# A change to a kernel

A Trainium2 kernel in Tile. Each change is traced through the code before it is run; then its result is given, and at the end why.

## The inputs

From the reference program:

~~~python
D_MODEL = 1024
BATCH = 1
SEQ = 1024
DEPTH = 1
DEC_BATCH = 8
DEC_SEQ = 8
PAST_LEN = 512
PAGE_SIZE = 128
N_BRANCH = 4
MIX_W = D_MODEL // 4
SB_HEADS = 4
SB_HD = MIX_W // SB_HEADS
SB_BLOCK = 128
SB_BIAS_INIT = -7.0
CONV_W = 3
RW_HD = 64
RW_HEADS = MIX_W // RW_HD
RW_DECAY_LORA = 32
RW_A_LORA = 32
RW_G_LORA = 64
RW_COLS = 3 * MIX_W + RW_DECAY_LORA + RW_A_LORA + RW_G_LORA
RW_GN_EPS = 64e-5
CHUNK = 128
SGU_GROUPS = 4
SGU_GD = MIX_W // SGU_GROUPS
N_MEM = 256
X_HEADS = 4
X_HD = D_MODEL // X_HEADS
D_FF = 4 * D_MODEL
ALPHA = (2 * DEPTH) ** 0.25
BETA = (8 * DEPTH) ** -0.25
LN_EPS = 1e-5
OFF_B = 3 * MIX_W
OFF_C = 6 * MIX_W
OFF_D = OFF_C + RW_COLS
IN_COLS = OFF_D + 2 * MIX_W
kernel_name = 'stickbreak_conv_rwkv7_sgu_hybrid_step'
~~~

The reference program's inputs, by name, type and shape:

~~~text
x_prompt: float32 [1, 1024, 1024]
x_sample: float32 [8, 8, 1024]
mem_prompt: float32 [1, 256, 1024]
cache_k: float32 [1, 40, 128, 4, 64]
cache_v: float32 [1, 40, 128, 4, 64]
page_table: int32 [8, 4]
cache_mem_k: float32 [1, 8, 256, 4, 256]
cache_mem_v: float32 [1, 8, 256, 4, 256]
state_conv: float32 [1, 8, 2, 256]
state_wkv: float32 [1, 8, 4, 64, 64]
state_shift: float32 [1, 8, 896]
w_in: float32 [1, 1024, 2944]
sb_bias: float32 [1, 4]
w_gate: float32 [1, 1024, 4096]
b_gate: float32 [1, 4096]
w_branch: float32 [1, 4, 256, 1024]
w_o: float32 [1, 1024, 1024]
conv_w: float32 [1, 3, 256]
rw_mu: float32 [1, 896]
rw_w0: float32 [1, 256]
rw_w2: float32 [1, 32, 256]
rw_a0: float32 [1, 256]
rw_a2: float32 [1, 32, 256]
rw_g2: float32 [1, 64, 256]
rw_kk: float32 [1, 256]
rw_ka: float32 [1, 256]
rw_rk: float32 [1, 4, 64]
rw_gn_g: float32 [1, 256]
rw_gn_b: float32 [1, 256]
sgu_ln_g: float32 [1, 256]
sgu_ln_b: float32 [1, 256]
sgu_ws: float32 [1, 4, 128, 128]
sgu_b: float32 [1, 4, 128]
w_mq: float32 [1, 1024, 1024]
w_mk: float32 [1, 1024, 1024]
w_mv: float32 [1, 1024, 1024]
w_mo: float32 [1, 1024, 1024]
w_up: float32 [1, 1024, 4096]
w_down: float32 [1, 4096, 1024]
ln1_g: float32 [1, 1024]
ln1_b: float32 [1, 1024]
ln2_g: float32 [1, 1024]
ln2_b: float32 [1, 1024]
ln3_g: float32 [1, 1024]
ln3_b: float32 [1, 1024]
~~~

## The kernel

This version passes the check below. Parts that the changes do not touch are left out, as marked.

~~~python
from contextlib import ExitStack
import numpy as np
import concourse.bass as bass
import concourse.tile as tile
from concourse import mybir
F32 = mybir.dt.float32
F32R = mybir.dt.float32r
I32 = mybir.dt.int32
AF = mybir.ActivationFunctionType
ALU = mybir.AluOpType
AX = mybir.AxisListType
PSUM = bass.MemoryType.PSUM
DRAM = bass.MemoryType.DRAM
T = 1088
NP = 1024
CH = ((0, 384), (384, 384), (768, 320))
DEC = float(np.exp(-0.5))
ALPHA = float(2.0 ** 0.25)
C_BG, C_CONV, C_MU, C_W0, C_A0, C_KK, C_KA, C_RK, C_GNG, C_GNB, C_SB = 0, 32, 38, 45, 47, 49, 51, 53, 55, 57, 59
NVEC = 63
CTEMPS = 7
ABUFS = 4
EARLY, LATE = (1, 3), (2, 0)
HR = (slice(0, 64), slice(64, 128))
def sv(a, x):
    return a.rearrange("p (s x) -> p s x", x=x)
MEM0, MEM1, MEM2 = 2, 0, 2
UNITS = dict(first=8, pre=1, blk=1, u1=1, u2=0, uw=0, chain=1, chain2=0, smp=1, norm=1, d0=1, d1=1, zp=1, zo=1, ysp=1, z=1, wt=0)
class Kern:
    def __init__(self, ctx, tc, I, O, dbg=None):
        self.ctx, self.tc, self.nc, self.I, self.O, self.dbg = ctx, tc, tc.nc, I, O, dbg
        self.wk2 = False
    def pool(self, name, bufs=1, **kw):
        if kw.get("space") is not DRAM:
            kw["reuse_waits"] = "tile"
        return self.tc.tile_pool(name=name, bufs=bufs, **kw)
    def g(self, name, shape=None, pool=None, dtype=F32):
        return (pool or self.gp).tile(shape or [128, 1152], dtype, name=name, tag="g")
    def mm_ps(self, name="mm"):
        self.mmi += 1
        return self.mmp[self.mmi % len(self.mmp)].tile([128, 512], F32, name=name, tag="mm")
    def wk_ps(self, name="wk", tag="wk"):
        return self.psw.tile([128, 512], F32, name=name, tag=tag, bufs=2 if tag == "wk" and self.wk2 else None)
    def act_tables(self, *after):
        ld = self.nc.scalar.preload_act_table_set("natural_log_exp_and_others")
        for a in after:
            self.tc.add_manual_dep(ld.ins, a.ins.name, mybir.DependencyInfo(mybir.DependencyClass.NoSync, mybir.DependencyReason.DATA),
                                   reason="the functions before it are in another set")
    def split_w(self, src, eng=None, pool=None):
# ... lines 50 to 52 left out
        else:
            self.wi += 1
            ph, pl = self.wp[self.wi % len(self.wp)]
        raw = self.wraw.tile([128, 1024], F32, name="wraw", tag="raw")
        nc.sync.dma_start(raw, src)
        hi = ph.tile([128, 1024], F32R, name="whi", tag="hi")
        lo = pl.tile([128, 1024], F32R, name="wlo", tag="lo")
        nc.scalar.copy(hi, raw)
        (eng or self.lo_eng).tensor_sub(lo, raw, hi.bitcast(F32))
        return hi, lo
    def gemm_b(self, ps, n, w, x, kts=8, first=True, last=True):
        nc = self.nc
        steps = []
        for kt in range(kts):
            (wh, wl), (xh, xl) = w(kt), x(kt)
            steps += [(wh, xh), (wh, xl), (wl, xh)]
        for i, (a, b) in enumerate(steps):
            nc.tensor.matmul(ps[:, :n], a, b, start=first and i == 0, stop=last and i == len(steps) - 1)
    def gemm_a(self, ps, n, t, act, w, kts=8):
        nc = self.nc
        steps = []
        for kt in range(kts):
            ah, al = act(kt, t)
            wh, wl = w(kt)
            steps += [(ah, wh), (ah, wl)] if t == 8 else [(ah, wh), (al, wh), (ah, wl)]
        for i, (a, b) in enumerate(steps):
            nc.tensor.matmul(ps[:, :n], a, b, start=i == 0, stop=i == len(steps) - 1)
    @staticmethod
    def chunk_act(hi, lo):
        def f(kt, t):
            c, o = (2, 256) if t == 8 else (t // 3, (t % 3) * 128)
            return hi[c][:, kt, o:o + 128], (None if t == 8 else lo[c][:, kt, o:o + 128])
        return f
    def split_act(self, ps, hi, lo, c, kt, off, n):
        nc = self.nc
        nc.scalar.copy(hi[c][:, kt, off:off + n], ps)
        nc.vector.tensor_sub(lo[c][:, kt, off:off + n], ps, hi[c][:, kt, off:off + n].bitcast(F32))
        e = off + n
        if c == 2 and e == 320:
            nc.vector.tensor_copy(hi[2][:, kt, 320:384], lo[2][:, kt, 256:320].bitcast(F32))
    def run(self):
        tc, nc, I, O = self.tc, self.nc, self.I, self.O
# ... lines 95 to 98 left out
        self.wraw = ctx.enter_context(self.pool("wraw", 2))
# ... lines 100 to 102 left out
        ident = self.ident = const.tile([128, 128], F32, name="ident")
        vec = self.vec = const.tile([128, NVEC], F32, name="vec")
        eps = self.eps = const.tile([128, 4], F32, name="eps")
# ... lines 106 to 113 left out
        self.hC = self.dr.tile([128, 7, 1097], F32, name="hC")
        self.hD = self.dr.tile([128, 9, 512], F32, name="hD")
        self.qk = self.dr.tile([4, 128, T], F32, name="qk")
        self.vA = self.dr.tile([2, 128, 1152], F32, name="vA")
        self.br = [self.dr.tile([2, 128, T], F32, name=f"br{i}") for i in range(4)]
        self.early = {i: self.dr.tile([8, 128, T], F32, name=f"gate{i}") for i in EARLY}
        self.mkv = self.dr.tile([2, 128, 2048], F32, name="mkv")
        self.bonus = self.dr.tile([128, 2, T], F32, name="bonus")
        self.x1d = self.dr.tile([9, 128, 1024], F32, name="x1d")
# ... lines 123 to 126 left out
        cc = s_c.enter_context(self.pool("cC", side="right"))
        self.psw = s_c.enter_context(self.pool("psc", 1, space=PSUM))
        self.psa = s_c.enter_context(self.pool("psa", 1, space=PSUM))
        self.wk2 = True
        self.h_c(cc)
        self.units = self.fillers()
        self.branch_c(cc)
        self.wk2 = False
        s_c.close()
        s_a = ExitStack()
# ... lines 137 to 139 left out
        self.psw = s_a.enter_context(self.pool("psA", 1, space=PSUM))
# ... lines 141 to 143 left out
        self.ab = s_a.enter_context(self.pool("aslots", ABUFS, side="right"))
# ... lines 145 to 154 left out
        self.psw = s_m.enter_context(self.pool("psg", 3, space=PSUM))
# ... lines 156 to 159 left out
        self.psw = ctx.enter_context(self.pool("psw2", 4, space=PSUM))
        self.rest(act, w)
    def fill(self, step):
        for _ in range(UNITS[step] if step else 1000):
            if next(self.units, None) is None:
                break
    def fillers(self):
# ... lines 167 to 170 left out
        with self.pool("early", 4) as ep:
# ... lines 172 to 176 left out
            for i in EARLY:
                for u in self.gate_early(ep, i):
                    yield u
                    k += 1
                    if k > MEM1 and k % MEM2 == 0 and next(mem, None):
                        yield 1
    def load_x(self, c):
        nc, I = self.nc, self.I
        n = CH[c][1]
        for k in range(8):
            rv = self.ct("xraw").rearrange("p r n -> p (r n)")[:, :n]
            nc.sync.dma_start(rv, I[f"x{c}"][:, k, :])
            nc.scalar.copy(self.xhi[c][:, k, :n], rv)
            nc.vector.tensor_sub(self.xlo[c][:, k, :n], rv, self.xhi[c][:, k, :n].bitcast(F32))
        if c == 2:
            nc.vector.tensor_copy(self.xhi[2][:, :, 320:384], self.xlo[2][:, :, 256:320].bitcast(F32))
    def h_tile(self, src, chunks=(0, 1, 2), w=None):
        hi, lo = w or self.split_w(src)
        for c in chunks:
            c0, n = CH[c]
            ps = self.mm_ps()
            self.gemm_b(ps, n, lambda kt: (hi[:, kt * 128:kt * 128 + 128], lo[:, kt * 128:kt * 128 + 128]),
                        lambda kt: (self.xhi[c][:, kt, :n], self.xlo[c][:, kt, :n]))
            yield c, c0, n, ps
    def h_a(self):
        nc, I, O = self.nc, self.I, self.O
        for m in range(4):
            st = self.g("stA", pool=self.db)
            for c, c0, n, ps in self.h_tile(I["w_in"][7 + m]):
                nc.scalar.copy(st[:, c0:c0 + n], ps[:, :n])
                if c < 2:
                    yield 1
            if m < 2:
                nc.gpsimd.dma_start(self.qk[m], st[:, :T])
            else:
                nc.gpsimd.dma_start(self.qk[m], st[:, :T])
                nc.gpsimd.dma_start(O["kT"][m - 2], st[:, :T])
            yield 1
        w = [self.split_w(I["w_v"][j]) for j in range(2)]
        wv = lambda kt: tuple(a[:, (kt % 4) * 256:(kt % 4) * 256 + 256] for a in w[kt // 4])
        st = [self.g("stv", [128, 9, 128], self.db) for _ in range(2)]
        for t in range(9):
# ... lines 219 to 228 left out
            if t < 8:
                yield 1
        for pr in range(2):
            nc.gpsimd.dma_start(self.vA[pr], st[pr].rearrange("p a b -> p (a b)"))
            nc.gpsimd.dma_start(O["v"][pr], st[pr].rearrange("p a b -> p (a b)"))
        yield 1
    def sb_chunk(self, ps, w, bias, carry, mask):
        nc = self.nc
        z, e = (self.ab.tile([128, 512], F32, name=x, tag=x) for x in ("z", "e"))
        nc.scalar.activation(z[:, :w], ps, AF.Identity, scale=0.125, bias=bias)
        nc.vector.tensor_scalar(e[:, :w], z[:, :w], 40.0, None, op0=ALU.min)
        if mask:
            mo, mw, m, neg = mask
            nc.gpsimd.tensor_add(z[:, mo:mo + mw], z[:, mo:mo + mw], neg)
        nc.scalar.activation(e[:, :w], e[:, :w], AF.Exp)
        nc.scalar.activation(e[:, :w], e[:, :w], AF.Ln, bias=self.eps[:, 2:3])
        nc.vector.tensor_max(e[:, :w], z[:, :w], e[:, :w])
        if mask:
            nc.vector.tensor_mul(e[:, mo:mo + mw], e[:, mo:mo + mw], m)
        rev = e[:, :w][:, ::-1]
        nc.vector.tensor_tensor_scan(rev, rev, rev, carry if carry is not None else 0.0, op0=ALU.add, op1=ALU.max)
        nc.vector.tensor_sub(z[:, :w], z[:, :w], e[:, :w])
        nc.scalar.activation(z[:, :w], z[:, :w], AF.Exp)
        return z, e
    def branch_a(self, ca):
        nc, I = self.nc, self.I
        am = ca.tile([128, 518], F32, name="am")
        nc.sync.dma_start(am, I["amask"])
        pt = ca.tile([128, 40], I32, name="pt")
        nc.sync.dma_start(pt, I["page_table"])
        ptf = ca.tile([128, 40], F32, name="ptf")
        nc.vector.tensor_copy(ptf, pt)
        nc.vector.tensor_scalar(ptf[:, 0:32], ptf[:, 0:32], 128.0, am[:, 512:513], op0=ALU.mult, op1=ALU.add)
        nc.vector.tensor_scalar(ptf[:, 32:40], ptf[:, 32:40], 32.0, am[:, 513:514], op0=ALU.mult, op1=ALU.add)
        rows = pt
        nc.vector.tensor_copy(rows, ptf)
        own = []
        for pr in range(2):
            qs = ca.tile([128, 64], F32, name="qs", tag="qs", bufs=2)
            nc.sync.dma_start(qs, self.qk[pr][:, NP:T])
            qb = ca.tile([128, 4, 4, 16], F32, name=f"qb{pr}")
# ... lines 270 to 273 left out
            kv = ca.tile([128, 192], F32, name=f"kv{pr}")
            nc.sync.dma_start(kv[:, 0:64], self.qk[2 + pr][:, NP:T])
            nc.sync.dma_start(kv[0:64, 64:192], self.vA[pr][0:64, NP:1152])
            qc = ca.tile([128, 8, 16], F32, name=f"qc{pr}")
            for par in range(2):
                nc.vector.tensor_copy(qc[:, par::2, :], qb[:, :, 3 * par, :])
            own.append((qb, kv, qc.rearrange("p s r -> p (s r)")))
        bias = ca.tile([128, 1], F32, name="sbb")
        nc.vector.tensor_mul(bias, self.vec[:, C_SB:C_SB + 1], am[:, 514:515])
        for h in range(1, 4):
            nc.vector.scalar_tensor_tensor(bias, self.vec[:, C_SB + h:C_SB + h + 1], am[:, 514 + h:515 + h], bias, op0=ALU.mult, op1=ALU.add)
        wP = ca.tile([128, 4, 8, 2, 16], F32, name="wP")
        for pr in range(2):
            if pr == 0:
                nc.gpsimd.memset(wP, 0.0)
            self.sample_a(pr, own, bias, am, rows, wP)
            kT, v = self.gp.tile([128, NP], F32, name="kT", tag="kT"), self.gp.tile([128, 8, 128], F32, name="v", tag="v")
            nc.sync.dma_start(kT, self.qk[2 + pr][:, 0:NP])
            nc.sync.dma_start(v.rearrange("p a b -> p (a b)"), self.vA[pr][:, 0:NP])
            for i4 in range(2):
                qT = self.gp.tile([128, 512], F32, name="qT", tag="qT")
                nc.sync.dma_start(qT, self.qk[pr][:, i4 * 512:i4 * 512 + 512])
                yo = self.ab.tile([128, 4, 128], F32, name="yo", tag="yo", bufs=1)
                for i in range(4 * i4, 4 * i4 + 4):
                    n = (i + 1) * 128
                    yps = self.wk_ps("yps", "y")
                    carry = [None, None]
                    for o in range(i // 4 * 512, -1, -512):
                        w = min(512, n - o)
                        zps = [self.psw.tile([128, 512], F32, name="z", tag="z", bufs=1) for _ in range(2)]
                        for hh in range(2):
                            nc.tensor.matmul(zps[hh][:, :w], qT[HR[hh], i % 4 * 128:i % 4 * 128 + 128], kT[HR[hh], o:o + w], start=True, stop=True)
                        for hh in range(2):
                            wt, S = self.sb_chunk(zps[hh][:, :w], w, self.vec[:, C_SB + 2 * pr + hh:C_SB + 2 * pr + hh + 1], carry[hh],
                                                  (i * 128 - o, 128, am[:, 0:128], am[:, 128:256]) if carry[hh] is None else None)
                            first, carry[hh] = carry[hh] is None, S[:, 0:1]
                            self.fill("z")
                            wT = self.ab.tile([128, 4, 128], F32, name="wT", tag="wT")
                            ps = self.transpose_sb([wt[:, j * 128:j * 128 + 128] for j in range(w // 128)])
                            nc.vector.tensor_copy(wT[:, :w // 128, :], ps[:, :w].rearrange("p (j q) -> p j q", q=128))
                            self.fill("wt")
                            for j in range(w // 128):
                                nc.tensor.matmul(yps[:, HR[hh]], wT[:, j, :], v[:, o // 128 + j, HR[hh]], start=first and hh == 0 and j == 0,
                                                 stop=o == 0 and hh == 1 and j == w // 128 - 1)
                    nc.vector.tensor_copy(yo[:, i % 4, :], yps[:, 0:128])
                yT = self.ab.tile([128, 512], F32, name="wT", tag="wT")
                nc.vector.tensor_copy(yT, self.transpose_sb([yo[:, j, :] for j in range(4)]))
                nc.gpsimd.dma_start(self.br[0][pr, :, i4 * 512:i4 * 512 + 512], yT)
    def transpose_sb(self, blocks):
        ps = self.psw.tile([128, 512], F32, name="wtp", tag="wtp", bufs=1)
        for j, b in enumerate(blocks):
            self.nc.tensor.transpose(ps[:b.shape[-1], j * 128:j * 128 + 128], b, self.ident)
        return ps
    def gather(self, t, src, rows, j):
        self.nc.gpsimd.indirect_dma_start(t, None, src, bass.IndirectOffsetOnAxis(ap=rows[:, j:j + 1], axis=0))
    def sample_a(self, s4, own, bias, am, rows, wP):
        nc, I = self.nc, self.I
        zp = self.psw.tile([128, 512], F32, name="zp", tag="d", bufs=1)
        q32 = lambda pr, s: own[pr][0][:, 2 * s4 + s // 2, 2 * (s % 2):2 * (s % 2) + 2, :].rearrange("p a b -> p (a b)")
        for p in range(2):
            for j in range(4):
                k2 = self.ab.tile([128, 512], F32, name="kp", tag="wT")
                for s in (2 * p, 2 * p + 1):
                    kp = k2[:, 256 * (s % 2):256 * (s % 2) + 256]
                    self.gather(kp, I["kpages"], rows, 16 * s4 + 4 * s + j)
                    for pr in range(2):
                        r = 64 * pr + 32 * p
                        nc.tensor.matmul(zp[r:r + 32, 128 * j:128 * j + 128], q32(pr, s), kp[:, 128 * pr:128 * pr + 128],
                                         start=s % 2 == 0, stop=s % 2 == 1)
                if j % 2:
                    self.fill("zp")
        zo = self.wk_ps("zo", "y")
        for pr in range(2):
            nc.tensor.matmul(zo[64 * pr:64 * pr + 64, 0:64], own[pr][2][:, 64 * s4:64 * s4 + 64], own[pr][1][:, 0:64], start=True, stop=True)
        m0 = 256 + 128 * s4
        wo, S = self.sb_chunk(zo[:, 0:64], 64, bias, None, (0, 64, am[:, m0:m0 + 64], am[:, m0 + 64:m0 + 128]))
        wp, _ = self.sb_chunk(zp, 512, bias, S[:, 0:1], None)
        self.fill("zo")
        ps = self.transpose_sb([wp[:, u::4] for u in range(4)])
        src = ps.rearrange("p (a s r) -> p a s r", s=2, r=16)
        dst = wP.rearrange("p u a s r -> p (u a) s r").rearrange("p (c t) s r -> p c (t s) r", t=2)
        for par in range(2):
            nc.vector.tensor_copy(dst[:, :, 3 * par, :], src[:, :, par, :])
        wTo = self.ab.tile([64, 128], F32, name="wTo", tag="yos", bufs=2)
        nc.vector.tensor_copy(wTo, self.transpose_sb([wo[:, 0:64]])[0:64, 0:128])
        y = self.psw.tile([128, 512], F32, name="ysp", tag="d", bufs=1)
        for pr in range(2):
            nc.tensor.matmul(y[64 * pr:64 * pr + 64, 0:128], wTo[:, 64 * pr:64 * pr + 64], own[pr][1][0:64, 64:192], start=True, stop=False)
        for s in range(4):
            vp = self.ab.tile([128, 4, 256], F32, name="vp", tag="vp", bufs=2)
            self.gather(vp.rearrange("p u f -> p (u f)"), I["vpages"], rows, 32 + 4 * s4 + s)
            self.fill("ysp")
            for u in range(4):
                for pr in range(2):
                    r = 64 * pr + 32 * (s // 2)
                    nc.tensor.matmul(y[r:r + 32, 0:128], wP[:, u, 4 * pr + s].rearrange("p a b -> p (a b)"), vp[:, u, 128 * pr:128 * pr + 128],
                                     start=False, stop=s % 2 == 1 and u == 3)
        ys = self.ab.tile([128, 128], F32, name="ys", tag="yos", bufs=2)
        nc.vector.tensor_copy(ys, y[:, 0:128])
        ps = self.transpose_sb([ys])
        yo = self.ab.tile([128, 64], F32, name="yos", tag="yos", bufs=2)
        for hh in range(2):
            nc.vector.tensor_copy(sv(yo[HR[hh]], 8), ps[HR[hh], 0:128].rearrange("p (s h q) -> p s h q", h=2, q=8)[:, :, hh, :])
        nc.gpsimd.dma_start(self.br[0][:, :, NP + 32 * s4:NP + 32 * s4 + 32].rearrange("r p n -> p r n"), yo.rearrange("p (r n) -> p r n", r=2))
    def branch_b(self):
        nc, I, O, db = self.nc, self.I, self.O, self.db
        for pr in range(2):
            col = lambda j: self.vec[:, C_CONV + 2 * j + pr:C_CONV + 2 * j + pr + 1]
            zp = self.g("zp", pool=db)
            smp = zp[:, 1026:1106].rearrange("p (s x) -> p s x", x=10)
            nc.vector.memset(zp[:, 0:2], 0.0)
            stc = self.sm.tile([128, 16], F32, name="stc", tag="stc")
            nc.sync.dma_start(stc, I["conv0"][pr])
            nc.vector.tensor_copy(smp[:, :, 0:2], stc.rearrange("p (s x) -> p s x", x=2))
            gc = self.g("gc", pool=db)
            for c, c0, n, ps in self.h_tile(I["w_in"][11 + 2 + pr]):
                nc.scalar.copy(gc[:, c0:c0 + n], ps[:, :n])
                yield 1
            for c, c0, n, ps in self.h_tile(I["w_in"][11 + 4 + pr]):
                m = min(n, NP - c0)
                nc.vector.tensor_mul(zp[:, 2 + c0:2 + c0 + m], gc[:, c0:c0 + m], ps[:, :m])
                if m < n:
                    nc.vector.tensor_mul(smp[:, :, 2:10], gc[:, NP:T].rearrange("p (s x) -> p s x", x=8),
                                         ps[:, m:n].rearrange("p (s x) -> p s x", x=8))
                yield 1
            cv = self.sm.tile([128, 9, 2], F32, name="cv", tag="cv")
            nc.vector.tensor_copy(cv[:, 0, :], zp[:, 1024:1026])
            nc.vector.tensor_copy(cv[:, 1:9, :], smp[:, :, 8:10])
            nc.gpsimd.dma_start(O["conv"][pr], cv.rearrange("p a b -> p (a b)"))
            y = self.g("yconv", pool=db)
            nc.vector.tensor_scalar(y[:, :1104], zp[:, 0:1104], col(0), None, op0=ALU.mult)
            for j in (1, 2):
                nc.vector.scalar_tensor_tensor(y[:, :1104], zp[:, j:j + 1104], col(j), y[:, :1104], op0=ALU.mult, op1=ALU.add)
            for c, c0, n, ps in self.h_tile(I["w_in"][11 + pr]):
                m = min(n, NP - c0)
# ... lines 409 to 413 left out
                if c < 2:
                    yield 1
            nc.gpsimd.dma_start(self.br[1][pr], gc[:, :T])
            yield 1
    def h_d(self):
        nc, I = self.nc, self.I
        for half in range(2):
            w = [self.split_w(I["w_d"][half * 2 + j]) for j in range(2)]
            wd = lambda kt: tuple(a[:, (kt % 4) * 256:(kt % 4) * 256 + 256] for a in w[kt // 4])
            for t0 in (0, 4, 8):
                st = self.g("stD", [128, 4, 256], self.db)
                nt = min(4, 9 - t0)
                for t in range(t0, t0 + nt):
# ... lines 427 to 431 left out
                    else:
                        nc.scalar.copy(d[0:64], ps[64:128, :256])
                        nc.vector.tensor_add(d[0:64], d[0:64], ps[0:64, :256])
                    yield 1
                P = 128 if t0 < 8 else 64
                nc.gpsimd.dma_start(self.hD[:P, t0:t0 + nt, half * 256:half * 256 + 256], st[:P, :nt])
    def branch_d(self, dp):
        nc, I, O = self.nc, self.I, self.O
        gb = dp.tile([128, 2, 256], F32, name="sgln")
        nc.sync.dma_start(gb.rearrange("p a b -> p (a b)"), I["sgu_ln"])
        sb = dp.tile([128, 8], F32, name="sgub")
        nc.sync.dma_start(sb, I["sgu_b"])
        ws = dp.tile([128, 4, 128], F32, name="ws")
        nc.sync.dma_start(ws.rearrange("p a b -> p (a b)"), I["sgu_ws"])
        w8 = dp.tile([64, 4, 64], F32, name="ws8")
        nc.sync.dma_start(w8.rearrange("p a b -> p (a b)"), I["sgu_ws8"])
        tm = dp.tile([128, 192], F32, name="tmask")
# ... lines 449 to 451 left out
        for t0, nt in ((0, 4), (4, 4), (8, 1)):
            P, w, b0 = (128, ws, 0) if t0 < 8 else (64, w8, 4)
            u, v = (dp.tile([128, 4, 256], F32, name=x, tag=x) for x in ("du", "dv"))
            last = []
            for hf, d in enumerate((u, v)):
                nc.sync.dma_start(d[:P, :nt], self.hD[:P, t0:t0 + nt, hf * 256:hf * 256 + 256])
                last.append(nc.scalar.activation(d[:P, :nt], d[:P, :nt], AF.Gelu_apprx_tanh))
            self.act_tables(*last)
            st, mv, rs = (dp.tile([128, 4, k], F32, name=x, tag=x) for x, k in (("dst", 6), ("dmv", 2), ("drs", 3)))
# ... lines 461 to 474 left out
            for g in range(4):
                e = slice(64 * g, 64 * g + 64)
                ps = self.psw.tile([128, 512], F32, name="dg", tag="d", bufs=1)
# ... lines 478 to 481 left out
            for pr in range(2):
                ps = self.psw.tile([128, 512], F32, name="dtr", tag="d", bufs=1)
# ... lines 484 to 486 left out
                yT = dp.tile([128, 512], F32, name="yTD", tag="yTD")
                nc.scalar.copy(yT[:, :n], ps[:, :n])
                nc.gpsimd.dma_start(self.br[3][pr, :, t0 * 128:t0 * 128 + n], yT[:, :n])
    def layer_norm(self, d, P, n, g, b):
        nc = self.nc
        ng = (n + 511) // 512
        st = self.sm.tile([128, 2, 6], F32, name="bn", tag="bn")
        for i in range(ng):
            nc.vector.bn_stats(st[:P, i, :], d[:, i * 512:min(n, i * 512 + 512)])
        mv = self.sm.tile([128, 2], F32, name="mv", tag="bnmv")
        nc.vector.bn_aggr(mv[:P], st[:P, :ng, :])
        rs = self.sm.tile([128, 3], F32, name="rs", tag="bnrs")
# ... lines 499 to 504 left out
    def ct(self, name, tag="t"):
        return self.tp.tile([128, 2, 264], F32, name=name, tag=tag, bufs=CTEMPS if tag == "t" else 4)
    def cf(self, name, n, tag="t"):
        return self.ct(name, tag).rearrange("p r n -> p (r n)")[:, :2 * n].rearrange("p (r n) -> p r n", n=n)
    def h_c(self, cc):
        nc, I, O = self.nc, self.I, self.O
        sh0 = cc.tile([128, 56], F32, name="sh0")
        shn = cc.tile([128, 7, 9], F32, name="shn")
        nc.sync.dma_start(sh0, I["shift0"])
        st, w = {}, {}
        def head(m):
            st[m] = t = self.g("stC", pool=self.db)
            nc.vector.memset(t[:, 0:1], 0.0)
            nc.vector.tensor_copy(sv(t[:, 1025:1097], 9)[:, :, 0:1], sh0[:, 8 * m:8 * m + 8].rearrange("p (s x) -> p s x", x=1))
        def part(m, chunks):
            smp = sv(st[m][:, 1025:1097], 9)
            for c, c0, n, ps in self.h_tile(None, chunks, w[m]):
                k = min(n, NP - c0)
                nc.scalar.copy(st[m][:, 1 + c0:1 + c0 + k], ps[:, :k])
                if k < n:
                    nc.scalar.copy(smp[:, :, 1:9], sv(ps[:, k:n], 8))
        def tail(m):
            nc.vector.tensor_copy(shn[:, m, 0:1], st[m][:, 1024:1025])
            nc.vector.tensor_copy(shn[:, m, 1:9].rearrange("p (s x) -> p s x", x=1), sv(st[m][:, 1025:1097], 9)[:, :, 8:9])
            nc.gpsimd.dma_start(self.hC[:, m], st[m][:, :1097])
# ... lines 530 to 545 left out
    def branch_c(self, cc):
        nc, I, O = self.nc, self.I, self.O
        vec = self.vec
        self.cc = cc
        cm = self.cm = cc.tile([128, 648], F32, name="cmask")
        self.lw = cc.tile([128, 256], F32, name="lw")
        self.smask = cc.tile([128, 320], F32, name="smask")
        self.omu = cc.tile([128, 7], F32, name="omu")
# ... lines 554 to 557 left out
        self.S = [cc.tile([128, 2, 2, 64], F32, name=f"S{i}") for i in range(2)]
# ... lines 559 to 561 left out
        TT = self.TT = cc.tile([128, 8, 128], F32, name="TT")
# ... lines 563 to 581 left out
        for hh in range(2):
            nc.gpsimd.dma_start(O["p_wkv"][HR[hh]], self.S[0][HR[hh], :, hh, :])
    def c_pre(self, c):
        nc, vec, cc = self.nc, self.vec, self.cc
        smp = c == 4
        n, x, o, w = (64, 8, 1025, 72) if smp else (256, 64, 256 * c, 257)
        ns = n // x
        V = lambda q, pr: vec[:, q + pr:q + pr + 1]
        flat = lambda a: a.rearrange("p r n -> p (r n)")
        by = lambda a: a.rearrange("p r (s x) -> p (r s) x", x=x)
        d = {"c": c, "n": n, "x": x, "ns": ns}
        def shifted(m, k, name, tag="t"):
            raw, xs = self.ct("raw"), self.cf(name, n, tag)
            nc.sync.dma_start(raw[:, :k, :w], self.hC[:, m:m + k, o:o + w])
            for i in range(k):
                mu, om = vec[:, C_MU + m + i:C_MU + m + i + 1], self.omu[:, m + i:m + i + 1]
                if smp:
                    cur, prev, out = sv(raw[:, i, 0:72], 9)[:, :, 1:9], sv(raw[:, i, 0:72], 9)[:, :, 0:8], sv(xs[:, i], 8)
                else:
                    cur, prev, out = raw[:, i, 1:n + 1], raw[:, i, 0:n], xs[:, i]
                nc.scalar.mul(out, prev, mu)
                nc.vector.scalar_tensor_tensor(out, cur, om, out, op0=ALU.mult, op1=ALU.add)
            return xs
        def headsum(a):
            ps = self.wk_ps("hs")
            nc.tensor.matmul(ps[:, :2 * n].rearrange("p (r n) -> p r n", n=n), self.bones, a, start=True, stop=True)
            return ps[:, :2 * n].rearrange("p (r n) -> p r n", n=n)
        xl = shifted(6, 1, "xl")[:, 0]
        tl = d["tl"] = cc.tile([128, 256], F32, name="tl", tag="tl", bufs=3)
# ... lines 611 to 614 left out
        for rows, dst, b in ((slice(0, 32), sg, C_W0), (slice(32, 64), a, C_A0)):
# ... lines 616 to 623 left out
        for pr in range(2):
            nc.vector.tensor_tensor_scan(sg[:, pr], self.smask[:, 256:320] if smp else self.smask[:, 0:256], sg[:, pr], 0.0, op0=ALU.mult, op1=ALU.add)
        Pp = flat(self.ct("Pp"))[:, :2 * ns * (x + 1)].rearrange("p (s x) -> p s x", x=x + 1)
        pc = d["pc"] = cc.tile([128, 2, 8], F32, name="pc", tag="pc", bufs=2)
# ... lines 628 to 645 left out
        for pr in range(2):
# ... lines 647 to 651 left out
        at, bh, kh, v = (self.cf(q, n, "v") for q in ("at", "bh", "kh", "v"))
        rt = flat(cc.tile([128, 2, 256], F32, name="rt", tag="rt", bufs=2))[:, :2 * n].rearrange("p (r n) -> p r n", n=n)
# ... lines 654 to 656 left out
        for pr in range(2):
# ... lines 658 to 662 left out
        for pr in range(2):
            nc.vector.scalar_tensor_tensor(r[:, pr], r[:, pr], V(C_RK, pr), k[:, pr], op0=ALU.mult, op1=ALU.mult)
        raw = self.ct("raw")
# ... lines 666 to 678 left out
        d.update(at=at, bh=bh, kh=kh, v=v, rt=rt)
        return d
    def rsqrt(self, s, r, out, eng=None):
        nc = self.nc
        eng = eng or nc.vector
        nc.scalar.activation(r, s, AF.Ln)
        nc.scalar.activation(r, r, AF.Exp, scale=-0.5)
        nc.vector.tensor_mul(s, s, r)
        eng.tensor_mul(out, out, r)
        nc.vector.tensor_mul(s, s, r)
        nc.vector.tensor_scalar(s, s, -0.5, 1.5, op0=ALU.mult, op1=ALU.add)
        nc.vector.tensor_mul(out, out, s)
    def c_blocks(self, d):
        nc, cm, cc = self.nc, self.cm, self.cc
        smp = d["c"] == 4
        nblk, nb = (1, 64) if smp else (2, 128)
        at, bh, kh, rt, v = (d[q] for q in ("at", "bh", "kh", "rt", "v"))
        tok = d["tok"] = cc.tile([128, 4, 3, 128], F32, name="tok", tag="tok", bufs=2)
        X = d["X"] = cc.tile([128, 4, 2, 2, 64], F32, name="X", tag="X", bufs=2)
        Y = d["Y"] = cc.tile([128, 2, 256], F32, name="Y", tag="Y", bufs=2)
        LM = cc.tile([128, 4, 2, 2, 128], F32, name="LM", tag="LM", bufs=2)
# ... lines 700 to 704 left out
        for pr in range(2):
            for b in range(nblk):
# ... lines 707 to 712 left out
                lm = cc.tile([128, 2, 2, 128], F32, name="lm", tag="lm", bufs=2)
                for hh in range(2):
                    g = self.psw.tile([128, 4, 128], F32, name="gr", tag="gr", bufs=2)
# ... lines 716 to 727 left out
    def c_solve(self, d):
        nc, cc, c = self.nc, self.cc, d["c"]
        L = d["L"]
        Ld = self.dr.tile([4, 8, 32, 32], F32, name="Ld", tag=f"Ld{c}")
        Li = cc.tile([128, 32, 32], F32, name="Li", tag="Li")
        Ti = cc.tile([128, 8, 32], F32, name="Ti", tag="Ti")
        tp = cc.tile([128, 8, 32], F32, name="tpr", tag="tpr")
# ... lines 735 to 747 left out
        Td = self.dr.tile([4, 8, 8, 4, 32], F32, name="Td", tag=f"Td{c}")
        nc.sync.dma_start(Td.rearrange("q i l e t -> e (q i) l t"), Ti)
        TT = self.TT
        for q in range(4):
            nc.sync.dma_start(TT[32 * q:32 * q + 32, :, 32 * q:32 * q + 32], Td[q].rearrange("i l e t -> (l e) i t"))
    def c_uw(self, d):
        nc, cc = self.nc, self.cc
        smp = d["c"] == 4
        nblk, nb = (1, 64) if smp else (2, 128)
        TT, X, L = self.TT, d["X"], d["L"]
        WT = d["WT"] = cc.tile([128, 2, 256], F32, name="WT", tag="WT")
        Xf = X.rearrange("p b h k f -> p (b h k f)")
        if not smp:
            p1 = []
            for pr in range(2):
                p1.append(self.wk_ps("u1"))
# ... lines 764 to 766 left out
            for pr in range(2):
                e1 = self.ct("e1").rearrange("p r n -> p (r n)")[:, 0:512].rearrange("p (h f) -> p h f", f=128)
                nc.scalar.copy(e1.rearrange("p h f -> p (h f)"), p1[pr])
                p2 = self.psw.tile([128, 512], F32, name="u2", tag="gr", bufs=2)
# ... lines 771 to 775 left out
        for pr in range(2):
            ps = self.wk_ps("uw")
# ... lines 778 to 786 left out
    def c_chain(self, d):
# ... lines 788 to 791 left out
        U = d["X"].rearrange("p (r b) h k i -> p b r h k i", b=2)
        flat = lambda a: a.rearrange("p h i -> p (h i)")
        S, S2 = self.S
        for hh in range(2):
            nc.vector.tensor_mul(S2[HR[hh], :, hh, :], S[HR[hh], :, hh, :], pc[HR[hh], :, 4:5].to_broadcast([64, 2, 64]))
        S, S2 = S2, S
        for kx in range(4):
            b, q, ts = kx // 2, HR[kx % 2], slice(64 * kx, 64 * kx + 64)
            SA = cc.tile([128, 2, 2, 64], F32, name="SA", tag="SA", bufs=2)
            st = self.psa.tile([128, 2, 512], F32, name="st", tag="st")
# ... lines 802 to 805 left out
            tmp = cc.tile([128, 2, 64], F32, name="tmpS", tag="tmpS")
# ... lines 807 to 826 left out
    def c_sample(self, d):
        nc, I, O, cm, cc = self.nc, self.I, self.O, self.cm, self.cc
        tok, Mrb, X, WT, rt, Y, pc = (d[q] for q in ("tok", "Mrb", "X", "WT", "rt", "Y", "pc"))
        for pr in range(2):
# ... lines 831 to 837 left out
            st = self.psa.tile([128, 2, 512], F32, name="sas", tag="st")
            snp = self.psw.tile([128, 512], F32, name="snp", tag="gr", bufs=2)
            SA = cc.tile([128, 128], F32, name="SAs", tag="SA", bufs=2)
            for hh in range(2):
                R = HR[hh]
# ... lines 843 to 858 left out
    def c_norm(self, d):
        nc, vec, cc, n = self.nc, self.vec, self.cc, d["n"]
        V = lambda q, pr: vec[:, q + pr:q + pr + 1]
        c0 = NP if d["c"] == 4 else 256 * d["c"]
        Y = d["Y"][:, :, :n]
        q, q2 = self.cf("gnq", n), self.cf("gnr", n)
        bo = cc.tile([128, 2, 256], F32, name="bor", tag="bor")[:, :, :n]
# ... lines 866 to 877 left out
        for pr in range(2):
# ... lines 879 to 882 left out
        for pr in range(2):
# ... lines 884 to 886 left out
    def mem_kv(self, mp):
        nc, I, O = self.nc, self.I, self.O
        mh, ml = [], []
        for j in range(2):
            raw = self.wraw.tile([128, 1024], F32, name="mraw", tag="raw")
            nc.sync.dma_start(raw, I["memT"][j])
            h = mp.tile([128, 4, 256], F32R, name=f"memh{j}")
            l = mp.tile([128, 4, 256], F32R, name=f"meml{j}")
# ... lines 895 to 900 left out
        for m in range(16):
# ... lines 902 to 904 left out
            st = mp.tile([128, 256], F32, name="mst", tag="mst", bufs=2)
# ... lines 906 to 909 left out
            else:
# ... lines 911 to 914 left out
                st = mp.tile([128, 256], F32, name="mst", tag="mst", bufs=2)
# ... lines 916 to 921 left out
    def load_br(self, pool, i):
        nc = self.nc
        bh = [self.g("bhi", pool=pool, dtype=F32R) for _ in range(2)]
        bl = [self.g("blo", pool=pool, dtype=F32R) for _ in range(2)]
        for c, (c0, n) in enumerate(CH):
            raw = self.wraw.tile([128, 1024], F32, name="braw", tag="raw")
            rv = raw[:, :2 * n].rearrange("p (k n) -> p k n", n=n)
            nc.sync.dma_start(rv, self.br[i][:, :, c0:c0 + n].rearrange("k p n -> p k n"))
            for k in range(2):
                nc.scalar.copy(bh[k][:, c0:c0 + n], rv[:, k, :])
                nc.vector.tensor_sub(bl[k][:, c0:c0 + n], rv[:, k, :], bh[k][:, c0:c0 + n].bitcast(F32))
        return bh, bl
    def gate_w(self, i, m):
        nc, I = self.nc, self.I
        w = self.split_w(I["w_gate"][8 * i + m])
        raw = self.wraw.tile([128, 1024], F32, name="pwr", tag="raw")[:, :256]
        nc.sync.dma_start(raw, I["w_br"][i, m])
        ph = self.pw.tile([128, 256], F32R, name="pwh", tag="pwh", bufs=2)
        pl = self.pw.tile([128, 256], F32R, name="pwl", tag="pwl", bufs=2)
        nc.scalar.copy(ph, raw)
        nc.vector.tensor_sub(pl, raw, ph.bitcast(F32))
        return w, (ph, pl)
    def gate_tile(self, i, m, br, pp_ps, sgp, early=False, w=None):
        nc, I = self.nc, self.I
        bh, bl = br
        (hi, lo), (ph, pl) = w or self.gate_w(i, m)
        for c, (c0, n) in enumerate(CH):
# ... lines 949 to 955 left out
            sg = sgp.tile([128, 384], F32, name="sg", tag="sg", bufs=2 if early else 3)
            b = 8 * i + m
            if early:
                r, d = sg[:, :n], sgp.tile([128, 384], F32, name="sd", tag="sd", bufs=2)[:, :n]
# ... lines 960 to 971 left out
    def gate_early(self, pool, i):
        w = self.gate_w(i, 0)
        br = self.load_br(pool, i)
        for m in range(8):
            for c, (cs, p) in enumerate(self.gate_tile(i, m, br, lambda: self.mm_ps("pp"), pool, True, None if m else w)):
                self.nc.sync.dma_start(self.early[i][m, :, cs], p)
                yield 1
    def gates(self, w3):
        nc, I, mp = self.nc, self.I, self.mp
# ... lines 981 to 983 left out
        def add(i, m):
            if i == LATE[0]:
                mix.append(self.g("mix", pool=self.xp))
                nc.sync.dma_start(mix[m][:, :T], self.early[EARLY[0]][m])
                ad = self.sp.tile([128, T], F32, name="add", tag="add", bufs=2)
                nc.sync.dma_start(ad, self.early[EARLY[1]][m])
                nc.gpsimd.tensor_add(mix[m][:, :T], mix[m][:, :T], ad)
            for cs, p in self.gate_tile(i, m, br, lambda: self.wk_ps("pp"), self.sp, w=None if i != LATE[0] or m else w):
                nc.gpsimd.tensor_add(mix[m][:, cs], mix[m][:, cs], p)
                yield
# ... lines 994 to 1013 left out
    def new_act(self):
        hi = [self.ap.tile([128, 8, 384], F32R, name=f"ah{c}") for c in range(3)]
        lo = [self.ap.tile([128, 8, 384 if c < 2 else 320], F32R, name=f"al{c}") for c in range(3)]
        return hi, lo
    def split_mix(self, mix, act, c):
        nc = self.nc
        hi, lo = act
        c0, n = CH[c]
        for m in range(8):
            src = mix[m][:, c0:c0 + n]
            nc.scalar.copy(hi[c][:, m, :n], src)
            nc.vector.tensor_sub(lo[c][:, m, :n], src, hi[c][:, m, :n].bitcast(F32))
            if c == 2:
                nc.vector.tensor_copy(hi[2][:, m, 320:384], lo[2][:, m, 256:320].bitcast(F32))
    def out_proj(self, act, wsrc, xsrc, lnw, spill=None, w0=None):
# ... lines 1029 to 1033 left out
        for half in range(2):
# ... lines 1035 to 1037 left out
            for t in range(9):
                P = 128 if t < 8 else 64
# ... lines 1040 to 1046 left out
                if t == 8:
                    ex = self.exp.tile([64, 512], F32, name="ex8", tag="ex8", bufs=1)
# ... lines 1049 to 1060 left out
    def norm_rows(self, d, P, g, b):
        nc = self.nc
        st = self.sm.tile([128, 2, 6], F32, name="bn", tag="bn")
        for i in range(2):
            nc.vector.bn_stats(st[:P, i, :], d[:, i * 512:i * 512 + 512])
        mv = self.sm.tile([128, 2], F32, name="mv", tag="bnmv")
        nc.vector.bn_aggr(mv[:P], st[:P])
        rs = self.sm.tile([128, 2], F32, name="rs", tag="bnrs")
# ... lines 1069 to 1076 left out
    def to_act(self, act, y, t):
        nc = self.nc
        hi, lo = act
        P = 128 if t < 8 else 64
# ... lines 1081 to 1092 left out
    def softmax(self, ps, name="pT"):
        nc, sm = self.nc, self.pm
        v = ps.rearrange("p (h k) -> p h k", k=256)
        mx = sm.tile([128, 2], F32, name="mx", tag="mx", bufs=2)
        nc.vector.tensor_reduce(mx, v, axis=AX.X, op=ALU.max)
        nc.vector.tensor_scalar(mx, mx, -0.0625, None, op0=ALU.mult)
        p = sm.tile([128, 2, 256], F32, name="p", tag="p", bufs=2)
        su = sm.tile([128, 2], F32, name="su", tag="su", bufs=2)
# ... lines 1101 to 1109 left out
        pT = sm.tile([128, 4, 128], F32, name=name, tag=name, bufs=2 if name == "pT" else 1)
        nc.scalar.copy(pT.rearrange("p a b -> p (a b)"), tp)
        return pT
    def sample_x(self, qs, split):
        nc, I, pm = self.nc, self.I, self.pm
        sel = pm.tile([64, 32], F32, name="sel")
        nc.sync.dma_start(sel, I["sel"])
        z = pm.tile([128, 512], F32, name="zs")
        def own(src, name):
            t = self.gp.tile([128, 4, 4, 64], F32R, name=name, tag="g")
            nc.vector.memset(t.rearrange("p a s x -> p (a s x)").bitcast(F32), 0.0)
            t4 = t.rearrange("p (a b) s x -> p a b s x", b=2)
            for s4 in range(4):
                v, c = src(s4), 8 * s4
                nc.scalar.copy(t4[:, :, :, s4, c:c + 8], v)
                nc.vector.tensor_sub(t4[:, :, :, s4, 32 + c:40 + c], v, t4[:, :, :, s4, c:c + 8].bitcast(F32))
            return t
        parts = [(s2, hp) for s2 in range(2) for hp in range(2)]
        for s2, hp in parts:
# ... lines 1129 to 1138 left out
            r, lo = slice(64 * s2 + 32 * hp, 64 * s2 + 32 * hp + 32), pm.tile([128, 512], F32, name="slo", tag="p", bufs=2)
# ... lines 1140 to 1142 left out
        for s2, hp in parts:
# ... lines 1144 to 1153 left out
            o = pm.tile([128, 512], F32, name="so", tag="p", bufs=2)
# ... lines 1155 to 1159 left out
    def rest(self, act, w):
        nc, I, O, ctx = self.nc, self.I, self.O, self.ctx
# ... lines 1162 to 1165 left out
        rows = lambda d: (lambda t: d[t * 128:min(T, t * 128 + 128)])
        s_mk = ExitStack()
        pm = self.pm = s_mk.enter_context(self.pool("mkv"))
        mk, mv = pm.tile([128, 8, 256], F32, name="mk"), pm.tile([128, 2, 1024], F32, name="mv")
# ... lines 1170 to 1173 left out
        at = self.new_act()
        qs = pm.tile([128, 8, 64], F32, name="qs")
# ... lines 1176 to 1185 left out
        def split(ps, n, c, o, ks):
            nc.scalar.copy(at[0][c][:, ks, o:o + n], ps)
            nc.vector.tensor_sub(at[1][c][:, ks, o:o + n], ps, at[0][c][:, ks, o:o + n].bitcast(F32))
# ... lines 1189 to 1209 left out
        for _ in sample:
# ... lines 1211 to 1216 left out
        def up(m, pool):
            h_, l_ = self.g("fh", pool=fp, dtype=F32R), self.g("fl", pool=pool, dtype=F32R)
            hi, lo = self.split_w(I["w_up"][m])
            for c, (c0, n) in enumerate(CH):
# ... lines 1221 to 1223 left out
                r = rp.tile([128, 384], F32, name="r", tag="r")
# ... lines 1225 to 1230 left out
        def down(ms, hl, last=None):
            w = [self.split_w(I["w_down"][m]) for m in ms]
            act = lambda kt, t: tuple(a[:, t * 128:t * 128 + 128] for a in hl[kt])
            for t in (range(9) if not last else (8, *range(8))):
                P = 128 if t < 8 else 64
                for half in range(2):
# ... lines 1237 to 1243 left out
                    if t == 8:
                        ex = self.exp.tile([64, 512], F32, name="ex8", tag="ex8", bufs=1)
# ... lines 1246 to 1254 left out
        gb = [self.ap.tile([128, 1024], F32, name=x, tag="ah0" if i else "al0") for i, x in enumerate(("lng", "lnb"))]
# ... lines 1256 to 1258 left out
def _ktiles(w, m):
    M = w.shape[1]
    return w.reshape(8, 128, M // m, m).transpose(2, 1, 0, 3)
def _consts():
# ... lines 1263 to 1278 left out
    am = np.zeros((128, 518), f)
# ... lines 1280 to 1282 left out
        own = (4 * h + s % 64 // 16 == t // 8) & (t % 8 < s % 8)
# ... lines 1284 to 1292 left out
    return {"sel": np.tile(np.eye(32, dtype=f), (2, 1)), "cmask": cm, "amask": am, "tmask": tm, "smask": np.tile(sm, (128, 1)), "teye": te.reshape(128, 8, 32), "ident": np.eye(128, dtype=f)}
def _prep(a):
# ... lines 1295 to 1319 left out
    d["page_table"] = np.concatenate([np.tile(pt.reshape(1, 32), (128, 1)), np.repeat(pt.T, 32, 0)], 1)
# ... lines 1321 to 1324 left out
    rep = lambda v: np.tile(v.reshape(1, -1), (128, 1))
# ... lines 1326 to 1339 left out
    sb[:64, 4:8] = np.tile(b[:8], (8, 1))
# ... lines 1341 to 1346 left out
_OUTS = {"y": (T, 1024), "kT": (2, 128, T), "v": (2, 128, 1152), "mkT": (128, 8, 256), "mv": (128, 2, 1024), "conv": (2, 128, 18),
# ... lines 1348 to 1366 left out
def _build(tc, ins, outs):
    with ExitStack() as ctx:
        Kern(ctx, tc, ins, outs).run()
def kernel(**inputs):
    import concourse.bacc as bacc
    from concourse.bass_utils import run_bass_kernel_spmd
    arrays = _prep({k: np.asarray(v) for k, v in inputs.items()})
    nc = bacc.Bacc("TRN2", target_bir_lowering=False, num_devices=1)
    ins = {k: nc.dram_tensor(f"in_{k}", v.shape, mybir.dt.from_np(v.dtype), kind="ExternalInput").ap() for k, v in arrays.items()}
    outs = {k: nc.dram_tensor(f"out_{k}", s, F32, kind="ExternalOutput").ap() for k, s in _OUTS.items()}
    with tile.TileContext(nc) as tc:
        _build(tc, ins, outs)
    r = run_bass_kernel_spmd(nc, [{f"in_{k}": v for k, v in arrays.items()}], core_ids=[0])
    return _post({k: r.results[0][f"out_{k}"] for k in _OUTS})
~~~

## The check

Each version is built for the chip and then run in the instruction-level simulator with its race detector on. The run must end, and the outputs must be finite and agree with the reference within bounds. A version can fail by a data race, a semaphore race, a deadlock, NaN or inf, wrong values, a read of memory that it has not written, or a refusal by the build. The simulator fills memory that was never written with NaN and refuses most reads of bytes that still belong to an earlier tile. Tile gives a tile its slot at its first write; tiles of one tag take their slots in the order in which the code first writes them, while other ready work may be reordered; a deadlock over slots is found when the kernel is built. The race detector takes semaphore waits and drains, with what follows from them, as order. Queue order serves between TensorE's matmuls and transposes, except in the row-tile case below; on another engine it does not order a compute instruction's write after an earlier compute instruction's read, whatever the distance. It also counts as data races, when nothing orders them, two engines on one PSUM bank and 32-partition quadrant, reads included; two matmuls from different row tiles of one tiling mode into one bank and quadrant; and two Pool instructions in which different Q7 cores both read or both write the same 16 partitions, the cores being counted from each operand's start partition. A wait on an engine's compute instruction covers its earlier compute instructions. Most reads of SBUF or PSUM bytes last written under another tensor's name are refused, padding included.

## Change 1, to the kernel above

~~~diff
--- before.py
+++ after.py
@@ -24,8 +24,9 @@
 HR = (slice(0, 64), slice(64, 128))
 def sv(a, x):
     return a.rearrange("p (s x) -> p s x", x=x)
+AHEAD = 1
 MEM0, MEM1, MEM2 = 2, 0, 2
-UNITS = dict(first=8, pre=1, blk=1, u1=1, u2=0, uw=0, chain=1, chain2=0, smp=1, norm=1, d0=1, d1=1, zp=1, zo=1, ysp=1, z=1, wt=0)
+UNITS = dict(first=8, pre=1, blk=1, u1=1, u2=0, uw=0, chain=1, chain2=0, smp=1, norm=1, d0=1, d1=1, z=1, wt=0)
 class Kern:
     def __init__(self, ctx, tc, I, O, dbg=None):
         self.ctx, self.tc, self.nc, self.I, self.O, self.dbg = ctx, tc, tc.nc, I, O, dbg
@@ -286,7 +287,8 @@
         for pr in range(2):
             if pr == 0:
                 nc.gpsimd.memset(wP, 0.0)
-            self.sample_a(pr, own, bias, am, rows, wP)
+            smp = self.sample_a(pr, own, bias, am, rows, wP)
+            alone = False
             kT, v = self.gp.tile([128, NP], F32, name="kT", tag="kT"), self.gp.tile([128, 8, 128], F32, name="v", tag="v")
             nc.sync.dma_start(kT, self.qk[2 + pr][:, 0:NP])
             nc.sync.dma_start(v.rearrange("p a b -> p (a b)"), self.vA[pr][:, 0:NP])
@@ -308,6 +310,8 @@
                                                   (i * 128 - o, 128, am[:, 0:128], am[:, 128:256]) if carry[hh] is None else None)
                             first, carry[hh] = carry[hh] is None, S[:, 0:1]
                             self.fill("z")
+                            if not alone or o == 0 and hh == 1:
+                                alone = next(smp, False)
                             wT = self.ab.tile([128, 4, 128], F32, name="wT", tag="wT")
                             ps = self.transpose_sb([wt[:, j * 128:j * 128 + 128] for j in range(w // 128)])
                             nc.vector.tensor_copy(wT[:, :w // 128, :], ps[:, :w].rearrange("p (j q) -> p j q", q=128))
@@ -319,6 +323,8 @@
                 yT = self.ab.tile([128, 512], F32, name="wT", tag="wT")
                 nc.vector.tensor_copy(yT, self.transpose_sb([yo[:, j, :] for j in range(4)]))
                 nc.gpsimd.dma_start(self.br[0][pr, :, i4 * 512:i4 * 512 + 512], yT)
+            for _ in smp:
+                self.fill("z")
     def transpose_sb(self, blocks):
         ps = self.psw.tile([128, 512], F32, name="wtp", tag="wtp", bufs=1)
         for j, b in enumerate(blocks):
@@ -330,25 +336,31 @@
         nc, I = self.nc, self.I
         zp = self.psw.tile([128, 512], F32, name="zp", tag="d", bufs=1)
         q32 = lambda pr, s: own[pr][0][:, 2 * s4 + s // 2, 2 * (s % 2):2 * (s % 2) + 2, :].rearrange("p a b -> p (a b)")
+        def scores(p, j, kp):
+            for s in range(2):
+                for pr in range(2):
+                    r = 64 * pr + 32 * p
+                    nc.tensor.matmul(zp[r:r + 32, 128 * j:128 * j + 128], q32(pr, 2 * p + s), kp[:, s, 128 * pr:128 * pr + 128], start=s == 0, stop=s == 1)
+        ahead = []
         for p in range(2):
             for j in range(4):
-                k2 = self.ab.tile([128, 512], F32, name="kp", tag="wT")
-                for s in (2 * p, 2 * p + 1):
-                    kp = k2[:, 256 * (s % 2):256 * (s % 2) + 256]
-                    self.gather(kp, I["kpages"], rows, 16 * s4 + 4 * s + j)
-                    for pr in range(2):
-                        r = 64 * pr + 32 * p
-                        nc.tensor.matmul(zp[r:r + 32, 128 * j:128 * j + 128], q32(pr, s), kp[:, 128 * pr:128 * pr + 128],
-                                         start=s % 2 == 0, stop=s % 2 == 1)
-                if j % 2:
-                    self.fill("zp")
-        zo = self.wk_ps("zo", "y")
+                kp = self.ab.tile([128, 2, 256], F32, name="kp", tag="kp", bufs=2)
+                for s in range(2):
+                    self.gather(kp[:, s, :], I["kpages"], rows, 16 * s4 + 8 * p + 4 * s + j)
+                ahead.append((p, j, kp))
+                yield False
+                if len(ahead) > AHEAD:
+                    scores(*ahead.pop(0))
+        while ahead:
+            scores(*ahead.pop(0))
+        yield True
+        zo = self.psw.tile([128, 512], F32, name="zo", tag="z", bufs=1)
         for pr in range(2):
             nc.tensor.matmul(zo[64 * pr:64 * pr + 64, 0:64], own[pr][2][:, 64 * s4:64 * s4 + 64], own[pr][1][:, 0:64], start=True, stop=True)
         m0 = 256 + 128 * s4
         wo, S = self.sb_chunk(zo[:, 0:64], 64, bias, None, (0, 64, am[:, m0:m0 + 64], am[:, m0 + 64:m0 + 128]))
         wp, _ = self.sb_chunk(zp, 512, bias, S[:, 0:1], None)
-        self.fill("zo")
+        yield False
         ps = self.transpose_sb([wp[:, u::4] for u in range(4)])
         src = ps.rearrange("p (a s r) -> p a s r", s=2, r=16)
         dst = wP.rearrange("p u a s r -> p (u a) s r").rearrange("p (c t) s r -> p c (t s) r", t=2)
@@ -360,9 +372,9 @@
         for pr in range(2):
             nc.tensor.matmul(y[64 * pr:64 * pr + 64, 0:128], wTo[:, 64 * pr:64 * pr + 64], own[pr][1][0:64, 64:192], start=True, stop=False)
         for s in range(4):
-            vp = self.ab.tile([128, 4, 256], F32, name="vp", tag="vp", bufs=2)
+            vp = self.ab.tile([128, 4, 256], F32, name="vp", tag="vp", bufs=1)
             self.gather(vp.rearrange("p u f -> p (u f)"), I["vpages"], rows, 32 + 4 * s4 + s)
-            self.fill("ysp")
+            yield False
             for u in range(4):
                 for pr in range(2):
                     r = 64 * pr + 32 * (s // 2)
~~~

### Trace

**Step 1. The hunks.**
- Constants: `AHEAD = 1` is added; `UNITS` loses keys `zp`, `zo` and `ysp`.
- `branch_a`, top of the `pr` loop: `sample_a` is now a generator `smp`; flag `alone = False`.
- Inner loop: after `fill("z")`, `next(smp, False)` runs under `not alone or o == 0 and hh == 1`.
- End of the `pr` loop: `for _ in smp` drains it.
- `sample_a` scores: SBUF tag `kp` (2 slots) replaces `wT` tiles; matmuls into PSUM `zp` (tag `d`) run one gather late.
- `zo` moves from PSUM tag `y` to tag `z` (one slot).
- `fill("zo")` becomes `yield False`; `vp` goes from 2 slots to 1; `fill("ysp")` becomes a yield.

**Step 2. Names and keys.** The removed keys were used by `fill("zp")`, `fill("zo")` and `fill("ysp")`, all gone. Remaining printed calls use `"z"` and `"wt"`, both kept. `smp` in `branch_a` is a fresh local. No `KeyError` arises on printed lines.

**Step 3. The trips of the generator.** Inner steps per `pr`: i=0..3 give 2 each (8), and i=4..7 give 4 each (16), so 24.
- Nexts 1 to 8 (i=0..3) each issue a pair of gathers and stop at `yield False`.
- Next 9 (i=4, o=512, hh=0) issues the last scores and reaches `yield True`.
- o=512 hh=1 and o=0 hh=0 are skipped, because `alone` is True.
- Next 10 (i=4, o=0, hh=1) runs the `zo` stage and sets `alone` to False.
- Next 11 (i=5, o=512, hh=0) runs transposes, `wTo`, the opening of `y` and the first `vp` gather.
- Nexts 12, 13 and 14 (rest of i=5) handle s=1, 2, 3. Next 15 (i=6) finishes; later calls return False.

The final `for _ in smp` finds it exhausted. Everything completes before `pr` advances.

**Step 4. Index equality.** The old gather index was `16*s4+4*s+j` with s=2p or 2p+1; the new `16*s4+8*p+4*s+j` has s in 0..1. For p=1, s=1, j=2 both give 14+16*s4. `q32(pr, 2*p+s)` matches the old query, and `kp[:, s, 128*pr:...]` matches the old half of `k2`. The operand shapes are [128,32] and [128,128] as before.

**Step 5. `kp` slots.** Gathers 0 and 1 fill two slots. After the second yield `len(ahead)` is 2, so `scores` reads kp0 before gather 2 is written in code. Gather 2 waits only on that earlier read. At the end, `while ahead` pops the last tile. Each half of a tile is gathered before it is read. No cycle arises with two slots.

**Step 6. Accumulation in `zp`.** Does a new interleaving break has_written? Per quadrant r=64pr+32p, the start matmul (s=0) and the stop (s=1) of one j are in the same `scores` call. The other `pr` between them touches another quadrant. The Trainium skill's PSUM page confines a first_mm clear to one bank and the quadrants written, so matmuls inserted between calls, in banks `z`, `y`, `wtp` and `mm`, leave `zp` alone. Four quadrants times four column blocks of 128 are all written before `sb_chunk(zp, 512, ...)`.

**Step 7. `zo` in tag `z`, one slot.** The inner loop writes `zps[0]` and then `zps[1]` before `sb_chunk` of either. If `zo` were written after hh=0, it would wait for `zps[1]` to be read, and that read writes an `ab` tile `z` that comes after `wo`'s in order: a cycle. Can this happen? `zo` lies directly after `yield True`, which sets `alone`, so the next resume needs `o == 0 and hh == 1`. There `sb_chunk` for hh=1 has already been coded, so `zps[1]`'s only read precedes `zo`. The next `zps[0]` comes after `sb_chunk(zo...)`, whose first line reads `zo`. The cycle is closed off by the condition.

**Step 8. Why `zo` left tag `y`.** `yps` is allocated per i and is still to be accumulated at next 10. The default count of `psA` is 1, so `zo` in `y` would have waited on it. In tag `z` it does not.

**Step 9. SBUF tags `z` and `e`, four slots.** At next 10, live `z` tiles are `wt` of hh=1 (transposed after the stage), `wo` and `wp`: three; hh=0's has been transposed. Then i=5, hh=0 takes a slot: `wo`, `wp` and the new one, three again, before next 11 transposes the first two. For `e`, the carries from o=512 were read by the scans at o=0, `wo`'s `e` ends at `wp`'s scan, and `wp`'s ends with its subtraction. At i=5 one new carry lives across next 11. Four slots suffice everywhere.

**Step 10. Tags `wtp`, `yos`, `d`, `yo`.** Each `transpose_sb` in `sample_a` is consumed before the next yield, and the main loop's `ps` is requested after `next(smp)`. `wtp` with one slot is never held across a resume. `yos` holds `wTo` (read by the `y` matmuls), then `ys`, then `yos`, with two slots. `y` follows the last read of `zp` in tag `d`, and the next `pr`'s `zp` follows the copy of `y`. The main loop's `yo` tag is separate.

**Step 11. Accumulation in `y`.** The opening matmuls cover all four quadrants in columns 0:128 with `start=True`; the later ones use `start=False`. Resumes insert `yps`, `zps` and transposes between them, each in its own bank. The group keeps its bits. In the same way `yps` keeps its own: nothing of the sample path writes bank `y` now.

**Step 12. Row tiles.** `zps[1]` uses K=64 at partition 64; `zo` uses K=128 in the same bank. Between them lies the slot wait on ScalarE's read of `zps[1]`, so they are not concurrent. After `zo`, `zps[0]` waits for ScalarE's read of `zo`. `y` mixes K=64 and K=128 exactly in the former sequence, with gathers waited on between; both row tiles start at partition 0, and queue order serves.

**Step 13. `vp` with one slot.** Gather s, yield, eight matmuls, then gather s+1. Each gather waits on matmuls already coded. Nothing else holds the tag.

**Step 14. `wP`.** The memset sits before the first resume. For pr=1, the vector copies at next 11 follow pr=0's matmul reads, and Tile records that dependency. The zero blocks are untouched by `3 * par`.

**Step 15. SBUF space.** `kp` adds 2 × 2048 = 4096 bytes; `vp` drops one 4096-byte slot. The net is 0.

**Step 16. Filler count.** Nine fills per `pr` vanish (4+1+4), so 18 units fall later. `fill(None)` would run up to 1000, but the call that drains is in lines left out, as is much of `fillers`. Printed lines show no reader depending on the removed fills.

**Step 17. Weighing.** No fault was found. The riskiest new access is `zo`'s write into the single `z` bank while the main loop has two tiles in that tag; it is closed by `if not alone or o == 0 and hh == 1` with `yield True` directly before it. Residual risk lies in the unseen drain of the fillers and the builder's slot search. The forecast is that the version should pass.

Verdict before the run: it passes the check (chance of passing: 88 in 100).

### Result

The version passed the check.

## Why change 1 passed

A near version deadlocked:

~~~text
DeadlockException: Deadlock detected!
Tile vp_5924 (needed by I-5927, InstDMACopy from kernel.py::332) is waiting for a slot of tag 'vp' (without tag= or offset=, a tile's tag is its name) of pool 'aslots' (bufs=1); all of that tag's slots are held by vp_5839.
Tile qT_7392 (needed by I-7393, InstDMACopy from kernel.py::296) is waiting for a slot of tag 'qT' (without tag= or offset=, a tile's tag is its name) of pool 'gA' (bufs=2); all of that tag's slots are held by qT_5678, qT_6847.
Tile zo_5748 (needed by I-5749, InstMatmult from kernel.py::356) is waiting for a slot of tag 'z' of pool 'psA' (bufs=1); all of that tag's slots are held by z_5683.
[cut]
~~~

From that version to this one:

~~~diff
--- before.py
+++ after.py
@@ -289,4 +289,5 @@
                 nc.gpsimd.memset(wP, 0.0)
             smp = self.sample_a(pr, own, bias, am, rows, wP)
+            alone = False
             kT, v = self.gp.tile([128, NP], F32, name="kT", tag="kT"), self.gp.tile([128, 8, 128], F32, name="v", tag="v")
             nc.sync.dma_start(kT, self.qk[2 + pr][:, 0:NP])
@@ -310,5 +311,6 @@
                             first, carry[hh] = carry[hh] is None, S[:, 0:1]
                             self.fill("z")
-                            next(smp, None)
+                            if not alone or o == 0 and hh == 1:
+                                alone = next(smp, False)
                             wT = self.ab.tile([128, 4, 128], F32, name="wT", tag="wT")
                             ps = self.transpose_sb([wt[:, j * 128:j * 128 + 128] for j in range(w // 128)])
@@ -347,9 +349,10 @@
                     self.gather(kp[:, s, :], I["kpages"], rows, 16 * s4 + 8 * p + 4 * s + j)
                 ahead.append((p, j, kp))
-                yield
+                yield False
                 if len(ahead) > AHEAD:
                     scores(*ahead.pop(0))
         while ahead:
             scores(*ahead.pop(0))
+        yield True
         zo = self.psw.tile([128, 512], F32, name="zo", tag="z", bufs=1)
         for pr in range(2):
@@ -358,5 +361,5 @@
         wo, S = self.sb_chunk(zo[:, 0:64], 64, bias, None, (0, 64, am[:, m0:m0 + 64], am[:, m0 + 64:m0 + 128]))
         wp, _ = self.sb_chunk(zp, 512, bias, S[:, 0:1], None)
-        yield
+        yield False
         ps = self.transpose_sb([wp[:, u::4] for u in range(4)])
         src = ps.rearrange("p (a s r) -> p a s r", s=2, r=16)
@@ -372,5 +375,5 @@
             vp = self.ab.tile([128, 4, 256], F32, name="vp", tag="vp", bufs=1)
             self.gather(vp.rearrange("p u f -> p (u f)"), I["vpages"], rows, 32 + 4 * s4 + s)
-            yield
+            yield False
             for u in range(4):
                 for pr in range(2):
~~~

PSUM tag `z` has one slot, and `zo` now shares it with `zps`. Both `zps` matmuls are coded before either `sb_chunk`, so between hh=0 and hh=1 the slot's newest owner is `zps[1]`, still unread. Its reader is the first activation of hh=1's `sb_chunk`, which writes an SBUF tile of tag `z`.

The near version resumed with a bare `next(smp, None)`. Its ninth resume, at i=4, o=512, hh=0, ran straight from the last `scores` into `zo`. Then `zo` waits for `zps[1]` to be read. That reader's output tile comes after `wo`'s in the same SBUF tag, and `wo`'s is written only from `zo`. The build's message names this pair: `zo_5748` waits for tag `z` of `psA`, held by `z_5683`. The stalled `vp` and `qT` tiles are likely consequences.

Here `yield True` stands before `zo`, and `if not alone or o == 0 and hh == 1` delays the next resume to i=4, o=0, hh=1. By then the `sb_chunk` that reads `zps[1]` is coded, and `zo` is read before any later `zps[0]`. The deciding rule comes from the check's statement: slots are given at first write, in code order within a tag.

On a chip. No chip run of this version is shown, and a pass in the simulator leaves that open.

The trace in hindsight. The forecast was right. Step 7 decided it: it named the cycle through the single `z` slot and the SBUF `z` tiles, and step 3's count puts the `zo` stage at the tenth resume. The near version's message bears out that cycle. Recounted: 24 inner steps, 15 resumes, 4096 bytes added and 4096 removed, 18 fills gone. The pass settles the slot doubts of steps 5, 9, 10 and 13, and step 16's doubt about the later fills, which rested on the left-out `fillers` and its unseen drain. Step 8's wait of a `zo` in tag `y` was not run.

To carry over. When a generator's work is interleaved into a loop and borrows the loop's one-slot tag, check at the resume that first writes the borrower's tile that the slot's last tile already has its reader coded, or else that this reader does not wait on the borrower's work, as it does where its output tile queues behind the borrower's in another tag.
